# A change to a kernel

A Trainium2 kernel in Tile for eight cores. Each change is traced through the code before it is run; then its result is given, and at the end why.

## The inputs

From the reference program:

~~~python
D_MODEL = 2048
BATCH = 1
SEQ = 256
DEPTH = 1
HEAD_DIM = 128
N_HEADS_A = 8
N_HEADS_B = 8
D_A = N_HEADS_A * HEAD_DIM
D_B = N_HEADS_B * HEAD_DIM
D_MIX = D_A + D_B
IDX_HEADS = 16
IDX_DIM = 64
DSA_TOPK_MAX = 256
MOBA_BLOCK = 256
MOBA_TOPK_MAX = 3
DSA_Q_CHUNK = 64
MOBA_Q_CHUNK = 16
RMS_EPS = 1e-6
NEG_INF = -1e30
COL_WIDTHS = [D_A, D_A, D_A, D_A,
              IDX_HEADS * IDX_DIM, IDX_DIM, IDX_HEADS,
              D_B, D_B, D_B, D_B]
D_IN = sum(COL_WIDTHS)
COL_SPLITS = [int(s) for s in np.cumsum(COL_WIDTHS)[:-1]]
kernel_name = "hybrid_dsa_moba_adaln_block"
_drawn_inputs = setup_float32
def setup_float32(seed: int = 0) -> dict:
    key = jax.random.key(0)
    ks = jax.random.split(key, 12)
    nrm = jax.random.normal
    x = nrm(ks[0], (BATCH, SEQ, D_MODEL), jnp.float32)
    c = nrm(ks[1], (BATCH, D_MODEL), jnp.float32)
    w_ada = nrm(ks[2], (DEPTH, D_MODEL, 3 * D_MODEL), jnp.float32) * (0.5 * D_MODEL ** -0.5)
    b_ada = 0.01 * nrm(ks[3], (DEPTH, 3 * D_MODEL), jnp.float32)
    g_norm = 1.0 + 0.02 * nrm(ks[4], (DEPTH, D_MODEL), jnp.float32)
    w_in = nrm(ks[5], (DEPTH, D_MODEL, D_IN), jnp.float32) * D_MODEL ** -0.5
    q_norm_a = 1.0 + 0.02 * nrm(ks[6], (DEPTH, HEAD_DIM), jnp.float32)
    k_norm_a = 1.0 + 0.02 * nrm(ks[7], (DEPTH, HEAD_DIM), jnp.float32)
    k_norm_idx = 1.0 + 0.02 * nrm(ks[8], (DEPTH, IDX_DIM), jnp.float32)
    q_norm_b = 1.0 + 0.02 * nrm(ks[9], (DEPTH, HEAD_DIM), jnp.float32)
    k_norm_b = 1.0 + 0.02 * nrm(ks[10], (DEPTH, HEAD_DIM), jnp.float32)
    w_out = nrm(ks[11], (DEPTH, D_MIX, D_MODEL), jnp.float32) * D_MIX ** -0.5
    return {"x": x, "c": c, "w_ada": w_ada, "b_ada": b_ada, "g_norm": g_norm, "w_in": w_in,
            "q_norm_a": q_norm_a, "k_norm_a": k_norm_a, "k_norm_idx": k_norm_idx,
            "q_norm_b": q_norm_b, "k_norm_b": k_norm_b, "w_out": w_out}
def setup_float32(seed=0):
    import zlib
    import numpy as np
    out = dict(_drawn_inputs(seed))
    spreads = {}
    factors = {'b_ada': 7.178,
     'g_norm': 5.366,
     'q_norm_a': 8.0,
     'k_norm_a': 8.0,
     'k_norm_idx': 7.349,
     'q_norm_b': 8.0,
     'k_norm_b': 8.0}
    for name, (base, spread) in spreads.items():
        noise = np.random.default_rng([zlib.crc32(name.encode()), seed]).standard_normal(out[name].shape)
        drawn = base * np.exp(spread * noise) if base else spread * noise
        out[name] = __import__('jax').numpy.asarray(drawn.astype(out[name].dtype))
    for name, factor in factors.items():
        out[name] = (out[name] * factor).astype(out[name].dtype)
    return out
def setup_inputs():
    return {k: jnp.asarray(v).astype(jnp.bfloat16) for k, v in setup_float32(0).items()}
~~~

## The kernel

This version passes the check below.

~~~python
from concourse import mybir
import concourse.bass as bass
import numpy as np
BF = mybir.dt.bfloat16
F32 = mybir.dt.float32
F16 = mybir.dt.float16
AF = mybir.ActivationFunctionType
OP = mybir.AluOpType
AX = mybir.AxisListType
ALL = [list(range(8))]
M8 = ("core_a", "core_b", "hbm")
NEG = -1e30
def input_shard_spec():
    return {
        "x": (None, None, M8),
        "g_norm": (None, M8),
        "w_out": (None, None, M8),
    }
def _tables():
    h = np.arange(16)
    pc = np.zeros((8, 128, 12), np.float32)
    causal = np.zeros((8, 64, 128), np.float32)
    for j in range(8):
        pc[j, :, 0] = -(2.0 ** -(2 * (j % 4) + 1))
        pc[j, :, 1] = -(2.0 ** -(2 * (j % 4) + 2))
        pc[j, :, 2] = float(j < 4)
        pc[j, :, 3] = float(j >= 4)
        pc[j, 64 + h, 4 + (h // 2) % 4] = 1.0
        pc[j, 64 + h, 8 + (h // 8) * 2 + h % 2] = 1.0
        for u in range(2):
            for t in range(2):
                for i in range(16):
                    row = 128 * t + 16 * j + i
                    key = 128 * u + np.arange(128)
                    causal[j, 32 * u + 16 * t + i] = np.where(key <= row, 0.0, NEG)
    return pc, causal
def kernel(tc, ins, outs):
    nc = tc.nc
    out = outs[0]
    pc_np, causal_np = _tables()
    pc_d = nc.inline_tensor(pc_np, name="pct")
    causal_d = nc.inline_tensor(causal_np.astype(mybir.dt.np(BF)), name="causalt")
    SYNC = mybir.DependencyInfo(mybir.DependencyClass.Sync, mybir.DependencyReason.DATA)
    def after(a, b):
        tc.add_manual_dep(a.ins, b.ins.name, SYNC, reason="dma order")
    pid = nc.sync.partition_id()
    pida = nc.scalar.partition_id()
    w_in = ins["w_in"][0].rearrange("(k p) n -> p k n", p=128)
    w_idx = ins["w_in"][0].rearrange("(k t p) n -> p k t n", p=128, t=2)
    w_ada = ins["w_ada"][0].rearrange("(p k) n -> p k n", p=128)
    b_ada = ins["b_ada"]
    from contextlib import ExitStack
    ET = mybir.EngineType
    with ExitStack() as es:
        es.enter_context(tc.manual_schedule(engines={ET.PE, ET.Activation, ET.DVE, ET.SP}))
        sb = es.enter_context(tc.sbuf_pool(name="sb", bufs=1))
        pp = es.enter_context(tc.psum_pool(name="pp", bufs=8))
        def T(shape, dt, name):
            return sb.tile(shape, dt, name=name)
        def P(shape, dt=F32):
            return pp.tile(shape, dt, name="bank", tag="bank")
        def coll(name, dst, src, **kw):
            with tc.collective(replica_groups=ALL, shared_outs=[dst], sems=1, stream=name) as cc:
                inc = cc.remote_dma_broadcast_einops(dst, src, remote_sem=cc.sems[0], **kw)
                cc.wait_inc(cc.sems[0], inc, acquire=[dst])
        nc.scalar.preload_act_table_set("natural_log_exp_and_others")
        eps = T([128, 4], F32, "eps")
        nc.vector.memset(eps[:, 0:1], 1e-6)
        ones_bf = T([128, 512], BF, "ones_bf")
        nc.vector.memset(ones_bf[:], 1.0)
        ident_t = T([128, 128], F32, "ident")
        ident = ident_t[:]
        nc.vector.memset(ident, 1.0)
        nc.gpsimd.affine_select(out=ident, in_=ident, pattern=[[-1, 128]], compare_op=OP.is_equal, fill=0.0, base=0, channel_multiplier=1)
        ones_g = T([128, 128], F32, "ones_g")
        nc.vector.memset(ones_g[:], 1.0)
        rB = T([128, 128], BF, "rB")
        causal = T([128, 128], BF, "causal")
        ksq = T([128, 32], F32, "ksq")
        wl = T([128, 4, 32], F32, "wl")
        selp = T([128, 2, 128], F32, "selp")
        for z in (rB, causal, ksq, wl, selp):
            nc.vector.memset(z[:], 0.0)
        x_sb = T([128, 2, 256], BF, "x_sb")
        nc.scalar.dma_start(out=x_sb[:], in_=ins["x"][0].rearrange("(t p) n -> p t n", p=128))
        c_sb = T([128, 16], BF, "c_sb")
        nc.scalar.dma_start(out=c_sb[:], in_=ins["c"][0].rearrange("(p k) -> p k", p=128))
        ada = T([128, 2, 16, 256], BF, "ada")
        def load_ada(s, k0, k1):
            return nc.sync.dma_start(out=ada[:, s, k0:k1],
                                     in_=w_ada[:, k0:k1, bass.ds(pid * 256 + 2048 * s, 256)])
        load_ada(0, 0, 8)
        load_ada(0, 8, 12)
        ss = T([128, 2], F32, "ss")
        junk = T([128, 2, 256], F32, "junk")
        nc.scalar.activation(out=junk[:, 0], in_=x_sb[:, 0], func=AF.Square, accum_out=ss[:, 0:1])
        ss_op = nc.vector.scalar_tensor_tensor(out=junk[:, 1], in0=x_sb[:, 1], scalar=1.0, in1=x_sb[:, 1], op0=OP.mult, op1=OP.mult, accum_out=ss[:, 1:2])
        ssa = T([128, 8, 2], F32, "ssa")
        coll("X", ssa[:], ss[:], repeat="R p f -> S p R f")
        after(load_ada(0, 12, 16), ss_op)
        load_ada(1, 0, 8)
        pc = T([128, 12], F32, "pc")
        nc.sync.dma_start(out=pc[:], in_=pc_d[bass.ds(pid, 1)].rearrange("o p f -> p (o f)"))
        rA = T([4, 256], BF, "rA")
        nc.sync.dma_start(out=rA[0:3], in_=b_ada[0].rearrange("(s n) -> s n", s=3)[:, bass.ds(pid * 256, 256)])
        nc.sync.dma_start(out=rA[3:4], in_=ins["g_norm"][:, :])
        load_ada(1, 8, 16)
        widx = T([128, 2, 1104], BF, "widx")
        nc.sync.dma_start(out=widx[:], in_=w_idx[:, bass.ds(pid, 1), :, 4096:5200].rearrange("p o t n -> p (o t) n"))
        w4 = T([128, 4, 16, 256], BF, "w4")
        def load_w4(s, hf, k0=0, k1=8):
            k0, k1 = 8 * hf + k0, 8 * hf + k1
            return nc.sync.dma_start(
                out=w4[:, s, k0:k1],
                in_=w_in[:, k0:k1, bass.ds((pid // 4) * 4176 + pid * 256 + 1024 * s, 256)])
        load_w4(0, 0)
        for i, n in enumerate(["q_norm_a", "k_norm_a", "q_norm_b", "k_norm_b"]):
            nc.sync.dma_start(out=rB[i:i + 1], in_=ins[n][:, :])
        nc.sync.dma_start(out=rB[4:5, 0:64], in_=ins["k_norm_idx"][:, :])
        nc.sync.dma_start(out=causal[0:64], in_=causal_d[bass.ds(pid, 1)].rearrange("o p f -> p (o f)"))
        ident_bf = T([128, 128], BF, "ident_bf")
        nc.vector.tensor_copy(out=ident_bf[:], in_=ident)
        ss = T([128, 2], F32, "ss")
        junk = T([128, 256], F32, "junk")
        warm = P([128, 512])
        def heat(n):
            for _ in range(n):
                nc.tensor.matmul(warm[:], lhsT=ones_bf[:, 0:128], rhs=ones_bf[:], start=True, stop=True)
        dist = T([128, 2, 256], BF, "dist")
        nc.gpsimd.iota(dist[:], pattern=[[128, 2], [-1, 256]], base=0, channel_multiplier=1, allow_small_or_imprecise_dtypes=True)
        nc.gpsimd.affine_select(out=dist[:], in_=dist[:], pattern=[[128, 2], [-1, 256]], compare_op=OP.is_ge, fill=1e32, base=0, channel_multiplier=1)
        ce = T([128, 16], F32, "ce")
        nc.scalar.activation(out=ce[:], in_=c_sb[:], func=AF.Exp, scale=-1.0)
        nc.vector.tensor_scalar(out=ce[:], in0=ce[:], scalar1=1.0, scalar2=None, op0=OP.add)
        nc.vector.reciprocal(out=ce[:], in_=ce[:])
        cs = T([128, 16], F32, "cs")
        nc.vector.tensor_tensor(out=cs[:], in0=ce[:], in1=c_sb[:], op=OP.mult)
        chl = T([128, 16, 2], F16, "chl")
        nc.vector.tensor_copy(out=chl[:, :, 0], in_=cs[:])
        nc.vector.tensor_tensor(out=chl[:, :, 1], in0=cs[:], in1=chl[:, :, 0], op=OP.subtract)
        for u in range(2):
            nc.vector.tensor_reduce(out=selp[:, u, 32 * u:32 * u + 32], in_=ident.rearrange("p (b m) -> p m b", b=4), axis=AX.X, op=OP.add)
        aps = P([128, 2, 2, 2])
        def matvec(s, hf):
            for t in range(2):
                for k in range(8 * hf, 8 * hf + 8):
                    nc.tensor.matmul(aps[:, s, t], lhsT=ada[:, s, k, 128 * t:128 * t + 128], rhs=chl[:, k],
                                     start=(s == 0 and t == 0 and k == 0), stop=(k == 15), skip_group_check=True)
        matvec(0, 0)
        matvec(0, 1)
        sst = T([128, 2], F32, "sst")
        nc.vector.tensor_reduce(out=sst[:], in_=ssa[:].rearrange("p r t -> p t r"), axis=AX.X, op=OP.add)
        rstd = T([128, 2], F32, "rstd")
        nc.scalar.activation(out=rstd[:], in_=sst[:], func=AF.Ln, scale=1.0 / 2048, bias=eps[:, 0:1])
        nc.scalar.activation(out=rstd[:], in_=rstd[:], func=AF.Exp, scale=-0.5)
        xn = T([128, 2, 256], F32, "xn")
        for t in range(2):
            nc.vector.tensor_scalar(out=xn[:, t], in0=x_sb[:, t], scalar1=rstd[:, t:t + 1], scalar2=None, op0=OP.mult)
        xT = [P([128, 256]) for _ in range(2)]
        for t in range(2):
            for r in range(2):
                nc.tensor.transpose(xT[t][:, 128 * r:128 * r + 128], xn[:, r, 128 * t:128 * t + 128], ident)
        matvec(1, 0)
        vps = P([128, 2, 4], BF)
        for t in range(2):
            nc.tensor.transpose(vps[:, t], rA[:, 128 * t:128 * t + 128], ident_bf[0:4, 0:4])
        vec = T([128, 2, 4], F32, "vec")
        nc.vector.tensor_copy(out=vec[:], in_=vps[:])
        nc.vector.tensor_scalar(out=vec[:, :, 1], in0=vec[:, :, 1], scalar1=1.0, scalar2=None, op0=OP.add)
        bg1 = T([128, 2], F32, "bg1")
        nc.vector.tensor_tensor(out=bg1[:], in0=vec[:, :, 1], in1=vec[:, :, 3], op=OP.mult)
        shf = T([128, 2], F32, "shf")
        nc.vector.tensor_reduce(out=shf[:], in_=aps[:, 0], axis=AX.X, op=OP.add)
        nc.vector.tensor_tensor(out=shf[:], in0=shf[:], in1=vec[:, :, 0], op=OP.add)
        heat(2)
        matvec(1, 1)
        heat(3)
        gsc = T([128, 2], F32, "gsc")
        nc.vector.tensor_reduce(out=gsc[:], in_=aps[:, 1], axis=AX.X, op=OP.add)
        for t in range(2):
            nc.vector.tensor_scalar(out=gsc[:, t:t + 1], in0=gsc[:, t:t + 1], scalar1=vec[:, t, 3:4], scalar2=bg1[:, t:t + 1], op0=OP.mult, op1=OP.add)
        hi = T([128, 2, 256], F16, "hi")
        lo = T([128, 2, 256], F16, "lo")
        h32 = T([128, 2, 256], F32, "h32")
        nc.scalar.activation(out=hi[:, 0], in_=xT[0][:], func=AF.Identity, scale=gsc[:, 0:1], bias=shf[:, 0:1])
        nc.vector.tensor_scalar(out=hi[:, 1], in0=xT[1][:], scalar1=gsc[:, 1:2], scalar2=shf[:, 1:2], op0=OP.mult, op1=OP.add)
        nc.scalar.activation(out=h32[:, 0], in_=xT[0][:], func=AF.Identity, scale=gsc[:, 0:1], bias=shf[:, 0:1])
        nc.vector.tensor_scalar(out=h32[:, 1], in0=xT[1][:], scalar1=gsc[:, 1:2], scalar2=shf[:, 1:2], op0=OP.mult, op1=OP.add)
        hT = T([128, 8, 2, 256], F16, "hT")
        coll("H", hT[:].rearrange("p r t n -> p r (t n)"), hi[:].rearrange("p t n -> p (t n)"), repeat="R p f -> S p R f")
        for t in range(2):
            nc.vector.tensor_tensor(out=lo[:, t], in0=h32[:, t], in1=hi[:, t], op=OP.subtract)
        def part(ps, lw, passes=(0, 1)):
            for i in passes:
                for t in range(2):
                    nc.tensor.matmul(ps, lhsT=lw(t), rhs=(hi, lo)[i][:, t], start=(i == 0 and t == 0), stop=(i == 1 and t == 1))
        def spread(eng, dst, ps):
            o = dst.rearrange("p s (t i) -> p t s i", t=2)
            i_ = ps.rearrange("p (t s i) -> p t s i", t=2, s=8)
            if eng == 0:
                return nc.vector.tensor_copy(out=o, in_=i_)
            return nc.scalar.copy(out=o, in_=i_)
        sk = T([80, 8, 32], F32, "sk")
        kps = P([80, 256])
        klw = lambda t: widx[:, t, 1024:1104]
        qps = {(0, b): P([128, 256]) for b in range(2)}
        qlw = lambda g, b: lambda t: widx[:, t, 512 * g + 128 * b:512 * g + 128 * b + 128]
        part(kps[:], klw, (0,))
        for b in range(2):
            part(qps[0, b][:], qlw(0, b), (0,))
        part(kps[:], klw, (1,))
        spread(0, sk[:], kps[:])
        rk = T([80, 8, 32], F32, "rk")
        coll("K", rk[:], sk[:], rearrange="R p S f -> S p R f")
        rq, sqs = [], []
        for g in range(2):
            sqs.append(T([128, 8, 4, 32], F32, f"sq{g}"))
            rq.append(T([128, 8, 4, 32], F32, f"rq{g}"))
        def q_part(g, b):
            if (g, b) in qps:
                part(qps[g, b][:], qlw(g, b), (1,))
            else:
                qps[g, b] = P([128, 256])
                part(qps[g, b][:], qlw(g, b))
            return spread(1 - b % 2, sqs[g][:, :, b], qps[g, b][:])
        def q_send(g):
            coll(f"Q{g}", rq[g][:].rearrange("p r a b -> p r (a b)"), sqs[g][:].rearrange("p s a b -> p s (a b)"), rearrange="R p S f -> S p R f")
        for b in range(4):
            q0_evac = q_part(0, b)
        q_send(0)
        after(load_w4(0, 1, 0, 4), q0_evac)
        for b in range(3):
            q_part(1, b)
        kw = T([80, 32], F32, "kw")
        nc.vector.tensor_reduce(out=kw[:], in_=rk[:].rearrange("p r b -> p b r"), axis=AX.X, op=OP.add)
        nc.vector.tensor_tensor(out=ksq[0:64], in0=kw[0:64], in1=kw[0:64], op=OP.mult)
        nc.vector.tensor_tensor(out=wl[64:80], in0=kw[64:80].unsqueeze(1).broadcast_to([16, 4, 32]), in1=pc[64:80, 4:8].unsqueeze(2).broadcast_to([16, 4, 32]), op=OP.mult)
        q_evac = q_part(1, 3)
        q_send(1)
        def proj(s, ps, k0, k1, hs=(0, 1)):
            for h in hs:
                for k in range(k0, k1):
                    nc.tensor.matmul(ps[:, h], lhsT=w4[:, s, k, 128 * h:128 * h + 128], rhs=hT[:, k // 2, k % 2],
                                     start=(k == 0 and h == 0), stop=(k == 15), skip_group_check=True)
        def squares(s, ps):
            sq = T([128, 2, 256], BF, f"psq{s}")
            nc.scalar.activation(out=sq[:], in_=ps[:], func=AF.Square)
            return sq
        qproj = P([128, 2, 256])
        kproj = P([128, 2, 256])
        proj(0, qproj, 0, 3, (0,))
        kss = P([128, 32])
        nc.tensor.matmul(kss[:], lhsT=ones_g[:], rhs=ksq[:], start=True, stop=True)
        wvp = P([128, 4])
        nc.tensor.matmul(wvp[:], lhsT=wl[:].rearrange("p b r -> p (b r)"), rhs=pc[:, 8:12], start=True, stop=True)
        nps = P([128, 5])
        nc.tensor.matmul(nps[:], lhsT=rB[:], rhs=ident_bf[:, 0:5], start=True, stop=True)
        nv = T([128, 5], F32, "nv")
        nc.vector.tensor_copy(out=nv[:], in_=nps[:])
        gsel = T([128, 2], F32, "gsel")
        nc.vector.tensor_scalar(out=gsel[:], in0=nv[:, 0:2], scalar1=pc[:, 2:3], scalar2=None, op0=OP.mult)
        gsel2 = T([128, 2], F32, "gsel2")
        nc.vector.scalar_tensor_tensor(out=gsel2[:], in0=nv[:, 2:4], scalar=pc[:, 3:4], in1=gsel[:], op0=OP.mult, op1=OP.add)
        gqk = T([128, 1], F32, "gqk")
        nc.vector.scalar_tensor_tensor(out=gqk[:], in0=gsel2[:, 0:1], scalar=128.0 ** -0.5, in1=gsel2[:, 1:2], op0=OP.mult, op1=OP.mult)
        proj(0, qproj, 3, 8, (0,))
        kr = T([64, 32], F32, "kr")
        nc.scalar.activation(out=kr[:], in_=kss[0:64], func=AF.Ln, scale=1.0 / 64, bias=eps[0:64, 0:1])
        nc.scalar.activation(out=kr[:], in_=kr[:], func=AF.Exp, scale=-0.5)
        db = T([128, 2, 3, 128], BF, "db")
        for h in range(2):
            nc.scalar.mul(db[:, h, 0], dist[:, 0, 0:128], pc[:, h:h + 1])
            nc.scalar.mul(db[:, h, 1:3].rearrange("p u f -> p (u f)"), dist[:, 1], pc[:, h:h + 1])
        kn = T([128, 32], F32, "kn")
        nc.vector.scalar_tensor_tensor(out=kn[0:64], in0=kw[0:64], scalar=nv[0:64, 4:5], in1=kr[:], op0=OP.mult, op1=OP.mult)
        kn_op = nc.vector.tensor_copy(out=kn[64:128], in_=kn[0:64])
        kall = T([128, 8, 32], F32, "kall")
        coll("KN", kall[:], kn[:], repeat="R p f -> S p R f")
        wv = T([128, 4], F32, "wv")
        nc.vector.tensor_copy(out=wv[:], in_=wvp[:])
        wo = T([128, 16, 256], BF, "wo")
        w_out = ins["w_out"][0].rearrange("(k p) n -> p k n", p=128)
        after(load_w4(0, 1, 4, 8), kn_op)
        for s, hf in ((1, 0), (1, 1), (3, 0), (3, 1), (2, 0), (2, 1)):
            load_w4(s, hf)
        nc.sync.dma_start(out=wo[:, 0:4], in_=w_out[:, 0:4])
        proj(0, qproj, 0, 8, (1,))
        proj(0, qproj, 8, 12)
        kv = kall[:].rearrange("p r (t i) -> p t r i", t=2)
        score = P([128, 128])
        nc.tensor.matmul(score[:], lhsT=ident_bf[:], rhs=causal[:], start=True, stop=False, skip_group_check=True)
        qTs = []
        for g in range(2):
            qTs.append(T([128, 4, 32], F32, f"qT{g}"))
            nc.vector.tensor_reduce(out=qTs[g][:], in_=rq[g][:].rearrange("p r a b -> p a b r"), axis=AX.X, op=OP.add)
        for g in range(2):
            lgs = [P([128, 256]) for _ in range(2)]
            for e in range(2):
                nc.tensor.matmul(lgs[e][:].rearrange("p (t r i) -> p t r i", t=2, r=8),
                                 lhsT=qTs[g][64 * e:64 * e + 64].rearrange("p b r -> p (b r)"),
                                 rhs=kv[64 * e:64 * e + 64], start=True, stop=True)
            rl = T([128, 256], F32, f"rl{g}")
            nc.scalar.activation(out=rl[:], in_=lgs[0][:], func=AF.Relu)
            a1 = T([128, 256], F32, f"a1{g}")
            a2 = T([128, 256], F32, f"a2{g}")
            if g == 0:
                nc.vector.tensor_scalar(out=a1[:], in0=lgs[1][:], scalar1=0.0, scalar2=wv[:, 1:2], op0=OP.max, op1=OP.mult)
                nc.vector.scalar_tensor_tensor(out=a2[:], in0=rl[:], scalar=wv[:, 0:1], in1=a1[:], op0=OP.mult, op1=OP.add)
                a20 = a2
            else:
                rl1 = T([128, 256], F32, "rl11")
                nc.scalar.activation(out=rl1[:], in_=lgs[1][:], func=AF.Relu)
                nc.vector.scalar_tensor_tensor(out=a1[:], in0=rl[:], scalar=wv[:, 2:3], in1=a20[:], op0=OP.mult, op1=OP.add)
                nc.vector.scalar_tensor_tensor(out=a2[:], in0=rl1[:], scalar=wv[:, 3:4], in1=a1[:], op0=OP.mult, op1=OP.add)
        proj(0, qproj, 12, 16)
        qsq = squares(0, qproj)
        q16 = T([128, 2, 256], F16, "q16")
        nc.scalar.copy(out=q16[:], in_=qproj[:])
        def head_sum(a, last):
            for u in range(2):
                nc.tensor.matmul(score[:], lhsT=selp[:, u], rhs=a[:, 128 * u:128 * u + 128], start=False, stop=(last and u == 1), skip_group_check=True)
        proj(1, kproj, 0, 6, (0,))
        head_sum(a2, True)
        proj(1, kproj, 6, 8, (0,))
        wk = T([64, 128], F32, "wk")
        tk = T([64, 64], F32, "tk")
        for i in range(8):
            src = score if i == 0 else wk
            nc.vector.max(out=tk[:, 8 * i:8 * i + 8], in_=src[0:64])
            if i < 7:
                nc.vector.match_replace(out=wk[:], in_to_replace=tk[:, 8 * i:8 * i + 8], in_values=src[0:64], imm_value=-3e38)
        tks = T([64, 64], F32, "tks")
        nc.vector.tensor_copy(out=tks[0:32], in_=tk[32:64])
        nc.vector.tensor_copy(out=tks[32:64], in_=tk[0:32])
        tm = T([64, 64], F32, "tm")
        nc.vector.tensor_tensor(out=tm[:], in0=tk[:], in1=tks[:, ::-1], op=OP.max)
        th = T([64, 1], F32, "th")
        nc.vector.tensor_reduce(out=th[:], in_=tm[:], axis=AX.X, op=OP.min)
        mk = T([64, 128], BF, "mk")
        mk_op = nc.vector.tensor_scalar(out=mk[:], in0=score[0:64], scalar1=th[:], scalar2=NEG, op0=OP.is_lt, op1=OP.mult)
        ma = T([128, 4, 128], BF, "ma")
        coll("M", ma[:], mk[:], repeat="R (a i) f -> S (R i) a f", sizes={"a": 4})
        after(nc.sync.dma_start(out=wo[:, 4:16], in_=w_out[:, 4:16]), mk_op)
        adag = T([128, 16, 256], BF, "adag")
        for hf in range(2):
            nc.sync.dma_start(out=adag[:, 8 * hf:8 * hf + 8], in_=w_ada[:, 8 * hf:8 * hf + 8, bass.ds(pid * 256 + 4096, 256)])
        proj(1, kproj, 0, 8, (1,))
        rqp = P([128, 2, 2])
        for t in range(2):
            for h in range(2):
                nc.tensor.matmul(rqp[:, t, h:h + 1], lhsT=qsq[:, h, 128 * t:128 * t + 128], rhs=ones_bf[:, 0:1],
                                 start=(t == 0 and h == 0), stop=True, skip_group_check=True)
        rqn = T([128, 2, 2], F32, "rqn")
        nc.scalar.activation(out=rqn[:], in_=rqp[:], func=AF.Ln, scale=1.0 / 128, bias=eps[:, 0:1])
        nc.scalar.activation(out=rqn[:], in_=rqn[:], func=AF.Exp, scale=-0.5)
        proj(1, kproj, 8, 16)
        ksq2 = squares(1, kproj)
        kraw = T([128, 2, 256], F32, "kraw")
        nc.scalar.mul(kraw[:], kproj[:], gqk[:])
        zps = [P([128, 256]) for _ in range(2)]
        ze = T([128, 2, 256], F32, "ze")
        zs = T([128, 2, 256], F32, "zs")
        def zproj(h, k0, k1):
            for k in range(k0, k1):
                nc.tensor.matmul(zps[h][:], lhsT=w4[:, 3, k, 128 * h:128 * h + 128], rhs=hT[:, k // 2, k % 2],
                                 start=(k == 0), stop=(k == 15))
        zproj(0, 0, 6)
        ssp = P([128, 2, 256])
        nc.tensor.matmul(ssp[:], lhsT=ones_bf[:, 0:128], rhs=ksq2[:], start=True, stop=True)
        kr2 = T([128, 2, 256], F32, "kr2")
        nc.scalar.activation(out=kr2[:], in_=ssp[:], func=AF.Ln, scale=1.0 / 128, bias=eps[:, 0:1])
        nc.scalar.activation(out=kr2[:], in_=kr2[:], func=AF.Exp, scale=-0.5)
        k16 = T([128, 2, 256], F16, "k16")
        nc.vector.tensor_tensor(out=k16[:], in0=kraw[:], in1=kr2[:], op=OP.mult)
        zproj(0, 6, 16)
        zproj(1, 0, 8)
        def silu_z(h, steps):
            e = ze[:, h]
            if 0 in steps:
                nc.vector.tensor_scalar(out=e, in0=zps[h][:], scalar1=-40.0, scalar2=None, op0=OP.max)
                nc.scalar.activation(out=e, in_=e, func=AF.Exp, scale=-1.0)
            if 1 in steps:
                nc.scalar.activation(out=e, in_=e, func=AF.Ln, bias=1.0)
            if 2 in steps:
                nc.scalar.activation(out=e, in_=e, func=AF.Exp, scale=-1.0)
        vps2 = [P([128, 256]) for _ in range(2)]
        def vproj(t, k0, k1):
            for k in range(k0, k1):
                nc.tensor.matmul(vps2[t][:], lhsT=hT[:, k // 2, k % 2, 128 * t:128 * t + 128], rhs=w4[:, 2, k],
                                 start=(k == 0), stop=(k == 15))
        v = T([128, 2, 256], BF, "v")
        qk = []
        for t in range(2):
            ps = P([128, 2, 128 * (t + 1)])
            for h in range(2):
                nc.tensor.matmul(ps[:, h], lhsT=q16[:, h, 128 * t:128 * t + 128], rhs=k16[:, h, 0:128 * (t + 1)],
                                 start=(h == 0), stop=True, skip_group_check=True)
            qk.append(ps)
        zproj(1, 8, 16)
        B, S = [], []
        nms = []
        def scores(t):
            b = T([128, 2, t + 1, 128], BF, f"bias{t}")
            for h in range(2):
                nc.vector.scalar_tensor_tensor(
                    out=b[:, h], in0=ma[:, 1::2] if t else ma[:, 0:1], scalar=pc[:, 2:3],
                    in1=db[:, h, t:2 * t + 1], op0=OP.mult, op1=OP.add)
            B.append(b)
            sc = T([128, 2, 128 * (t + 1)], F32, f"sc{t}")
            for h in range(2):
                nc.vector.scalar_tensor_tensor(out=sc[:, h], in0=qk[t][:, h], scalar=rqn[:, t, h:h + 1],
                                               in1=B[t][:, h].rearrange("p u f -> p (u f)"), op0=OP.mult, op1=OP.add)
            S.append(sc)
            nms.append(T([128, 2], F32, f"nm{t}"))
            nc.vector.tensor_reduce(out=nms[t][:], in_=sc[:], axis=AX.X, op=OP.max, negate=True)
        silu_z(0, (0, 1, 2))
        scores(0)
        silu_z(1, (0, 1))
        scores(1)
        pr, dgs, ys, ls = [], [], [], []
        for t in range(2):
            n = 128 * (t + 1)
            p = T([128, 2, n], BF, f"p{t}")
            l = T([128, 2], F32, f"l{t}")
            for h in range(2):
                nc.scalar.activation(out=p[:, h], in_=S[t][:, h], func=AF.Exp, bias=nms[t][:, h:h + 1], accum_out=l[:, h:h + 1])
            pr.append(p)
            ls.append(l)
            if t == 0:
                silu_z(1, (2,))
        for t in range(2):
            dgs.append(T([128, 2, 128], BF, f"dg{t}"))
        def inv(t):
            rl = T([128, 2], F32, f"rl_{t}")
            nc.vector.reciprocal(out=rl[:], in_=ls[t][:])
            return rl
        def diag(t, h, rl):
            nc.vector.tensor_scalar(out=dgs[t][:, h], in0=ident, scalar1=rl[:, h:h + 1], scalar2=None, op0=OP.mult)
        rl0 = inv(0)
        for h in range(2):
            diag(0, h, rl0)
        for h in range(2):
            nc.vector.tensor_tensor(out=zs[:, h], in0=zps[h][:], in1=ze[:, h], op=OP.mult)
        def transp(t):
            pT = T([128, 2, t + 1, 128], BF, f"pT{t}")
            ptps = [P([128, t + 1, 128]) for _ in range(2)]
            for h in range(2):
                for u in range(t + 1):
                    nc.tensor.matmul(ptps[h][:, u], lhsT=pr[t][:, h, 128 * u:128 * u + 128], rhs=dgs[t][:, h], start=True, stop=True)
            nc.vector.tensor_copy(out=pT[:, 0], in_=ptps[0][:])
            if t == 0:
                nc.vector.tensor_copy(out=pT[:, 1], in_=ptps[1][:])
            else:
                nc.scalar.copy(out=pT[:, 1], in_=ptps[1][:])
            return pT
        def values(t, pT):
            op_ = P([128, 2, 128])
            for h in range(2):
                for u in range(t + 1):
                    nc.tensor.matmul(op_[:, h], lhsT=v[:, u, 128 * h:128 * h + 128], rhs=pT[:, h, u], start=(u == 0), stop=(u == t))
            y = T([128, 2, 128], BF, f"y{t}")
            nc.vector.tensor_tensor(out=y[:], in0=op_[:], in1=zs[:, :, 128 * t:128 * t + 128], op=OP.mult)
            ya = T([128, 8, 2, 128], BF, f"ya{t}")
            coll(f"Y{t}", ya[:].rearrange("p r a b -> p r (a b)"), y[:].rearrange("p a b -> p (a b)"), repeat="R p f -> S p R f")
            ys.append(ya)
        gps = P([128, 2, 2])
        def gate_part(t):
            for k in range(16):
                nc.tensor.matmul(gps[:, t], lhsT=adag[:, k, 128 * t:128 * t + 128], rhs=chl[:, k],
                                 start=(k == 0 and t == 0), stop=(k == 15), skip_group_check=True)
        vproj(0, 0, 16)
        nc.scalar.copy(out=v[:, 0], in_=vps2[0][:])
        pT0 = transp(0)
        vproj(1, 0, 5)
        rl1 = inv(1)
        diag(1, 0, rl1)
        values(0, pT0)
        diag(1, 1, rl1)
        vproj(1, 5, 10)
        pT1 = transp(1)
        vproj(1, 10, 16)
        nc.scalar.copy(out=v[:, 1], in_=vps2[1][:])
        gate_part(0)
        gate_part(1)
        gcol = T([128, 2], F32, "gcol")
        nc.vector.tensor_reduce(out=gcol[:], in_=gps[:], axis=AX.X, op=OP.add)
        nc.vector.tensor_tensor(out=gcol[:], in0=gcol[:], in1=vec[:, :, 2], op=OP.add)
        values(1, pT1)
        gcb = T([128, 2], BF, "gcb")
        nc.vector.tensor_copy(out=gcb[:], in_=gcol[:])
        gcl = T([128, 2], F32, "gcl")
        nc.vector.tensor_tensor(out=gcl[:], in0=gcol[:], in1=gcb[:], op=OP.subtract)
        gd = T([128, 2, 2, 128], BF, "gd")
        for i in range(2):
            nc.vector.tensor_scalar(out=gd[:, 0, i], in0=ident, scalar1=gcol[:, i:i + 1], scalar2=None, op0=OP.mult)
            nc.scalar.activation(out=gd[:, 1, i], in_=ident, func=AF.Identity, scale=gcl[:, i:i + 1])
        gate = T([128, 256], F32, "gate")
        ogs = []
        for t in range(2):
            ops = [P([128, 128]) for _ in range(2)]
            for c in range(2):
                for k in range(16):
                    nc.tensor.matmul(ops[c][:], lhsT=ys[t][:, k // 2, k % 2], rhs=wo[:, k, 128 * c:128 * c + 128], start=(k == 0), stop=(k == 15))
                if t == 0 and c == 0:
                    gbp = P([128, 256])
                    for i in range(2):
                        nc.tensor.matmul(gbp[:], lhsT=ones_bf[:, 0:128], rhs=gd[:, i].rearrange("p a b -> p (a b)"), start=(i == 0), stop=(i == 1))
                    nc.scalar.copy(out=gate[:], in_=gbp[:])
            gy = T([128, 256], F32, f"gy{t}")
            og = T([128, 8, 256], BF, f"og{t}")
            for c in range(2):
                o = T([128, 128], BF, f"o{t}{c}")
                cs_ = slice(128 * c, 128 * c + 128)
                nc.vector.tensor_tensor(out=gy[:, cs_], in0=ops[c][:], in1=gate[:, cs_], op=OP.mult)
                o_op = nc.vector.tensor_tensor(out=o[:], in0=gy[:, cs_], in1=x_sb[:, t, cs_], op=OP.add)
                coll(f"O{t}{c}", og[:, :, cs_], o[:], repeat="R p f -> S p R f")
            ogs.append(og)
        for t in range(2):
            st = nc.sync.dma_start(out=out[0, 128 * t:128 * t + 128, :], in_=ogs[t][:].rearrange("p r f -> p (r f)"))
            if t == 0:
                after(st, o_op)
~~~

## The check

Each version is built for the chip and then run in the instruction-level simulator with its race detector on. The run must end, and the outputs must be finite and agree with the reference within bounds. A version can fail by a data race, a semaphore race, a deadlock, NaN or inf, wrong values, a read of memory that it has not written, or a refusal by the build. The simulator fills memory that was never written with NaN and refuses most reads of bytes that still belong to an earlier tile. Tile gives a tile its slot at its first write; tiles of one tag take their slots in the order in which the code first writes them, while other ready work may be reordered; a deadlock over slots is found when the kernel is built. The race detector takes semaphore waits and drains, with what follows from them, as order. Queue order serves between TensorE's matmuls and transposes, except in the row-tile case below; on another engine it does not order a compute instruction's write after an earlier compute instruction's read, whatever the distance. It also counts as data races, when nothing orders them, two engines on one PSUM bank and 32-partition quadrant, reads included; two matmuls from different row tiles of one tiling mode into one bank and quadrant; and two Pool instructions in which different Q7 cores both read or both write the same 16 partitions, the cores being counted from each operand's start partition. A wait on an engine's compute instruction covers its earlier compute instructions. Most reads of SBUF or PSUM bytes last written under another tensor's name are refused, padding included.

## Change 1, to the kernel above

~~~diff
--- before.py
+++ after.py
@@ -340,10 +340,12 @@
         mk_op = nc.vector.tensor_scalar(out=mk[:], in0=score[0:64], scalar1=th[:], scalar2=NEG, op0=OP.is_lt, op1=OP.mult)
         ma = T([128, 4, 128], BF, "ma")
         coll("M", ma[:], mk[:], repeat="R (a i) f -> S (R i) a f", sizes={"a": 4})
-        after(nc.sync.dma_start(out=wo[:, 4:16], in_=w_out[:, 4:16]), mk_op)
         adag = T([128, 16, 256], BF, "adag")
         for hf in range(2):
-            nc.sync.dma_start(out=adag[:, 8 * hf:8 * hf + 8], in_=w_ada[:, 8 * hf:8 * hf + 8, bass.ds(pid * 256 + 4096, 256)])
+            ld = nc.sync.dma_start(out=adag[:, 8 * hf:8 * hf + 8], in_=w_ada[:, 8 * hf:8 * hf + 8, bass.ds(pid * 256 + 4096, 256)])
+            if hf == 0:
+                after(ld, mk_op)
+        nc.sync.dma_start(out=wo[:, 4:12], in_=w_out[:, 4:12])
         proj(1, kproj, 0, 8, (1,))
         rqp = P([128, 2, 2])
         for t in range(2):
@@ -377,12 +379,11 @@
         def silu_z(h, steps):
             e = ze[:, h]
             if 0 in steps:
-                nc.vector.tensor_scalar(out=e, in0=zps[h][:], scalar1=-40.0, scalar2=None, op0=OP.max)
+                nc.gpsimd.tensor_scalar(out=e, in0=zps[h][:], scalar1=-40.0, scalar2=None, op0=OP.max)
                 nc.scalar.activation(out=e, in_=e, func=AF.Exp, scale=-1.0)
-            if 1 in steps:
                 nc.scalar.activation(out=e, in_=e, func=AF.Ln, bias=1.0)
-            if 2 in steps:
                 nc.scalar.activation(out=e, in_=e, func=AF.Exp, scale=-1.0)
+                nc.gpsimd.tensor_tensor(out=zs[:, h], in0=zps[h][:], in1=e, op=OP.mult)
         vps2 = [P([128, 256]) for _ in range(2)]
         def vproj(t, k0, k1):
             for k in range(k0, k1):
@@ -399,59 +400,54 @@
         zproj(1, 8, 16)
         B, S = [], []
         nms = []
-        def scores(t):
+        def bias(t):
             b = T([128, 2, t + 1, 128], BF, f"bias{t}")
-            for h in range(2):
-                nc.vector.scalar_tensor_tensor(
-                    out=b[:, h], in0=ma[:, 1::2] if t else ma[:, 0:1], scalar=pc[:, 2:3],
-                    in1=db[:, h, t:2 * t + 1], op0=OP.mult, op1=OP.add)
+            nc.vector.scalar_tensor_tensor(
+                out=b[:], in0=(ma[:, 1::2] if t else ma[:, 0:1]).unsqueeze(1).broadcast_to([128, 2, t + 1, 128]),
+                scalar=pc[:, 2:3], in1=db[:, :, t:2 * t + 1], op0=OP.mult, op1=OP.add)
             B.append(b)
-            sc = T([128, 2, 128 * (t + 1)], F32, f"sc{t}")
-            for h in range(2):
-                nc.vector.scalar_tensor_tensor(out=sc[:, h], in0=qk[t][:, h], scalar=rqn[:, t, h:h + 1],
-                                               in1=B[t][:, h].rearrange("p u f -> p (u f)"), op0=OP.mult, op1=OP.add)
-            S.append(sc)
+            S.append(T([128, 2, 128 * (t + 1)], F32, f"sc{t}"))
+        def scores(t, h):
+            nc.vector.scalar_tensor_tensor(out=S[t][:, h], in0=qk[t][:, h], scalar=rqn[:, t, h:h + 1],
+                                           in1=B[t][:, h].rearrange("p u f -> p (u f)"), op0=OP.mult, op1=OP.add)
+        def rowmax(t):
             nms.append(T([128, 2], F32, f"nm{t}"))
-            nc.vector.tensor_reduce(out=nms[t][:], in_=sc[:], axis=AX.X, op=OP.max, negate=True)
-        silu_z(0, (0, 1, 2))
-        scores(0)
-        silu_z(1, (0, 1))
-        scores(1)
-        pr, dgs, ys, ls = [], [], [], []
-        for t in range(2):
-            n = 128 * (t + 1)
-            p = T([128, 2, n], BF, f"p{t}")
+            nc.vector.tensor_reduce(out=nms[t][:], in_=S[t][:], axis=AX.X, op=OP.max, negate=True)
+        pr, dgs, ys, ls, y_ops = [], [], [], [], []
+        for t in range(2):
+            dgs.append(T([128, 2, 128], BF, f"dg{t}"))
+        def exps(t):
+            p = T([128, 2, 128 * (t + 1)], BF, f"p{t}")
             l = T([128, 2], F32, f"l{t}")
             for h in range(2):
                 nc.scalar.activation(out=p[:, h], in_=S[t][:, h], func=AF.Exp, bias=nms[t][:, h:h + 1], accum_out=l[:, h:h + 1])
             pr.append(p)
             ls.append(l)
-            if t == 0:
-                silu_z(1, (2,))
-        for t in range(2):
-            dgs.append(T([128, 2, 128], BF, f"dg{t}"))
         def inv(t):
             rl = T([128, 2], F32, f"rl_{t}")
             nc.vector.reciprocal(out=rl[:], in_=ls[t][:])
-            return rl
-        def diag(t, h, rl):
-            nc.vector.tensor_scalar(out=dgs[t][:, h], in0=ident, scalar1=rl[:, h:h + 1], scalar2=None, op0=OP.mult)
-        rl0 = inv(0)
-        for h in range(2):
-            diag(0, h, rl0)
-        for h in range(2):
-            nc.vector.tensor_tensor(out=zs[:, h], in0=zps[h][:], in1=ze[:, h], op=OP.mult)
+            for h in range(2):
+                nc.vector.tensor_scalar(out=dgs[t][:, h], in0=ident, scalar1=rl[:, h:h + 1], scalar2=None, op0=OP.mult)
+        silu_z(0, (0,))
+        bias(0)
+        scores(0, 0)
+        scores(0, 1)
+        rowmax(0)
+        exps(0)
+        silu_z(1, (0,))
+        bias(1)
+        scores(1, 0)
+        inv(0)
+        scores(1, 1)
+        rowmax(1)
         def transp(t):
             pT = T([128, 2, t + 1, 128], BF, f"pT{t}")
             ptps = [P([128, t + 1, 128]) for _ in range(2)]
             for h in range(2):
                 for u in range(t + 1):
                     nc.tensor.matmul(ptps[h][:, u], lhsT=pr[t][:, h, 128 * u:128 * u + 128], rhs=dgs[t][:, h], start=True, stop=True)
-            nc.vector.tensor_copy(out=pT[:, 0], in_=ptps[0][:])
-            if t == 0:
-                nc.vector.tensor_copy(out=pT[:, 1], in_=ptps[1][:])
-            else:
-                nc.scalar.copy(out=pT[:, 1], in_=ptps[1][:])
+            (nc.vector.tensor_copy if t else nc.scalar.copy)(out=pT[:, 0], in_=ptps[0][:])
+            nc.scalar.copy(out=pT[:, 1], in_=ptps[1][:])
             return pT
         def values(t, pT):
             op_ = P([128, 2, 128])
@@ -459,7 +455,7 @@
                 for u in range(t + 1):
                     nc.tensor.matmul(op_[:, h], lhsT=v[:, u, 128 * h:128 * h + 128], rhs=pT[:, h, u], start=(u == 0), stop=(u == t))
             y = T([128, 2, 128], BF, f"y{t}")
-            nc.vector.tensor_tensor(out=y[:], in0=op_[:], in1=zs[:, :, 128 * t:128 * t + 128], op=OP.mult)
+            y_ops.append(nc.vector.tensor_tensor(out=y[:], in0=op_[:], in1=zs[:, :, 128 * t:128 * t + 128], op=OP.mult))
             ya = T([128, 8, 2, 128], BF, f"ya{t}")
             coll(f"Y{t}", ya[:].rearrange("p r a b -> p r (a b)"), y[:].rearrange("p a b -> p (a b)"), repeat="R p f -> S p R f")
             ys.append(ya)
@@ -469,23 +465,22 @@
                 nc.tensor.matmul(gps[:, t], lhsT=adag[:, k, 128 * t:128 * t + 128], rhs=chl[:, k],
                                  start=(k == 0 and t == 0), stop=(k == 15), skip_group_check=True)
         vproj(0, 0, 16)
+        pT0 = transp(0)
         nc.scalar.copy(out=v[:, 0], in_=vps2[0][:])
-        pT0 = transp(0)
+        exps(1)
         vproj(1, 0, 5)
-        rl1 = inv(1)
-        diag(1, 0, rl1)
         values(0, pT0)
-        diag(1, 1, rl1)
-        vproj(1, 5, 10)
+        after(nc.sync.dma_start(out=wo[:, 12:16], in_=w_out[:, 12:16]), y_ops[0])
+        inv(1)
+        vproj(1, 5, 16)
+        nc.scalar.copy(out=v[:, 1], in_=vps2[1][:])
         pT1 = transp(1)
-        vproj(1, 10, 16)
-        nc.scalar.copy(out=v[:, 1], in_=vps2[1][:])
         gate_part(0)
+        values(1, pT1)
         gate_part(1)
         gcol = T([128, 2], F32, "gcol")
         nc.vector.tensor_reduce(out=gcol[:], in_=gps[:], axis=AX.X, op=OP.add)
         nc.vector.tensor_tensor(out=gcol[:], in0=gcol[:], in1=vec[:, :, 2], op=OP.add)
-        values(1, pT1)
         gcb = T([128, 2], BF, "gcb")
         nc.vector.tensor_copy(out=gcb[:], in_=gcol[:])
         gcl = T([128, 2], F32, "gcl")
@@ -498,10 +493,10 @@
         ogs = []
         for t in range(2):
             ops = [P([128, 128]) for _ in range(2)]
-            for c in range(2):
-                for k in range(16):
+            for c, k0, k1 in ((0, 0, 12), (1, 0, 12), (0, 12, 16), (1, 12, 16)) if t == 0 else ((0, 0, 16), (1, 0, 16)):
+                for k in range(k0, k1):
                     nc.tensor.matmul(ops[c][:], lhsT=ys[t][:, k // 2, k % 2], rhs=wo[:, k, 128 * c:128 * c + 128], start=(k == 0), stop=(k == 15))
-                if t == 0 and c == 0:
+                if t == 0 and c == 1 and k0 == 0:
                     gbp = P([128, 256])
                     for i in range(2):
                         nc.tensor.matmul(gbp[:], lhsT=ones_bf[:, 0:128], rhs=gd[:, i].rearrange("p a b -> p (a b)"), start=(i == 0), stop=(i == 1))
~~~

### Trace

1. The diff, hunk by hunk.
   - Loads: `adag` halves are issued before `wo[:, 4:12]`; `after(..., mk_op)` moves to the first `adag` half; `wo[:, 12:16]` is split off.
   - `silu_z`: the clamp moves from `nc.vector` to `nc.gpsimd`; steps 1 and 2 merge into step 0; a Pool multiply writes `zs[:, h]` from `zps[h]` and `ze[:, h]`.
   - `scores` splits into `bias(t)` (one broadcast instruction for two heads), `scores(t, h)` and `rowmax(t)`.
   - `exps(t)` and `inv(t)` are formed; `inv` also writes `dgs[t]`; the vector `zs` multiplies go away.
   - `transp`: for t=0 both copies are on ScalarE; for t=1 they are one on VectorE and one on ScalarE.
   - `values`: the `y` instruction is kept in `y_ops`.
   - Schedule: `transp(0)` comes before the `v[:, 0]` copy, `exps(1)` comes later, `values(1, pT1)` comes between the two gate parts, and the `wo[:, 12:16]` load follows `y_ops[0]`.
   - Output loop: for t=0 the k range is 0..12 for both columns, then 12..16 for both; `gbp` comes after the second piece.

2. Loads. Is every row of `wo` written before it is read? `wo[:, 0:4]` is loaded earlier and unchanged, `wo[:, 4:12]` here, and `wo[:, 12:16]` after `values(0, pT0)`. Together they cover k = 0..15 once each, with no overlap. The reads are in the output loop, traced after all three. Tile adds the dependencies between load and matmul from the tile accesses. `adag` is one tile in two halves, k 0..7 and 8..15, read by `gate_part` later. The `after` edge names `ld`, which is the first half when `hf == 0`. The second half and `wo[:, 4:12]` need no data from `mk_op`. This closes.

3. `silu_z`, first line: `nc.gpsimd.tensor_scalar(out=e, in0=zps[h][:], scalar1=-40.0, ...)`. Which memory does each operand live in? `e = ze[:, h]`, with `ze = T([128, 2, 256], F32, "ze")`, so it comes from `sb`, which is SBUF. `zps = [P([128, 256]) for _ in range(2)]`, and `P` takes `pp.tile(...)`, with `pp = es.enter_context(tc.psum_pool(name="pp", bufs=8))`. So `in0` is a PSUM tile. It is the output of `zproj`, a TensorE matmul, which can only land in PSUM. The operand is therefore a PSUM bank read by GpSimd.

4. Is that legal? The Trainium skill's PSUM page states that GpSimd can neither read nor write PSUM, and that an operation there with a PSUM operand fails the compiler's verifier with a message that GPSIMD instructions cannot access PSUM. No copy to SBUF stands between `zproj` and this line: `zps[h]` is passed directly. Could the instruction be moved to another engine? It is written as `nc.gpsimd`, not `nc.any`, so the engine is fixed. The calls `silu_z(0, (0,))` and `silu_z(1, (0,))` have `0 in steps` true, so the line is traced at h=0 and again at h=1.

5. The second Pool instruction is `nc.gpsimd.tensor_tensor(out=zs[:, h], in0=zps[h][:], in1=e, op=OP.mult)`. Its `in0` is the same PSUM tile, so it breaks the same rule. Four instructions in all are affected: two per h. This does not depend on timing or data, so it is present on every schedule. The finding stands at building the kernel.

6. `bias(t)`. Are the shapes equal? For t=0, `ma[:, 0:1]` is [128, 1, 128], and unsqueezed and broadcast it is [128, 2, 1, 128]; `db[:, :, 0:1]` is [128, 2, 1, 128]; `b` is [128, 2, 1, 128]. For t=1, `ma[:, 1::2]` picks blocks 1 and 3, giving [128, 2, 128], broadcast to [128, 2, 2, 128]; `db[:, :, 1:3]` is [128, 2, 2, 128]. The broadcast adds a step of 0 on a source, after the partition dim, so dim 0 still steps one row. Each pattern has three dims after the partition. The values per head match the old two instructions. This closes on shapes and values.

7. `scores(t, h)` and `rowmax(t)`. `S[t]` is allocated in `bias(t)`, first written by `scores(t, 0)` and then `scores(t, 1)`, and `rowmax(t)` reads both heads after both. For t=1, `inv(0)` lies between the two heads and touches only `rl_0`, `ls[0]`, `dgs[0]` and `ident`. `B[t]` is indexed by t, and `bias(0)` is called before `bias(1)`, so the append order agrees.

8. `exps` and `inv`. `exps(0)` appends `pr[0]` and `ls[0]`; `inv(0)` follows. `exps(1)` runs after `transp(0)` and before `inv(1)`, so `ls[1]` exists; `nms[1]` comes from `rowmax(1)` earlier. `dgs` holds two tiles before the first `inv`. `transp(1)` reads `pr[1]` and `dgs[1]`, both written by then. On ScalarE, `exps(1)` depends on VectorE's `rowmax(1)`, which waits on `qk[1]` and on `ma`, not on any later ScalarE work. No cycle is seen.

9. PSUM slots. The first-write order in the tail is vps2[0], two `ptps`, vps2[1], `op_`, two `ptps`, `gps`, `op_`, then `ops` twice, `gbp`, and at t=1 `ops` twice again. Only `gps` moves ahead of... the second `op_`? The old code also ran both gate parts before `values(1, pT1)`, so `gps` was already ahead; what moves is `gate_part(1)`, to after `op_`, and it writes the open `gps` bank, which needs no new slot. In that bank the only `start` is at k=0, t=0, so t=1 finds clear bits and overwrites. `op_` is another bank. This closes.

10. The output loop at t=0. Pieces: (0, 0..11), (1, 0..11), `gbp`, (0, 12..15), (1, 12..15). `ops[0]` and `ops[1]` are separate tiles, hence separate banks, so interleaving two open groups does not clear either one's bits. `start` is at k=0 only and `stop` at k=15 only. The `gbp` condition `t == 0 and c == 1 and k0 == 0` is met once for t=0 and never for t=1. `gate` is written before the `gy` reads. This closes.

11. Weighing. The loads, shapes, score split and output loop hold. The clamp and the multiply on `nc.gpsimd` read `zps[h]`, which comes from the PSUM pool, and the engine has no PSUM access. That is a static operand violation, met when the instruction is built or verified, ahead of any simulated race or value. The forecast is a refusal by the build.

Verdict before the run: the build refuses it (chance of passing: 2 in 100).

### Result

The version was refused by the build.

~~~text
ValueError: I-620 (InstTensorScalarPtr): ins[0], tensor 'bank_566', is in PSUM, which the Pool engine (nc.gpsimd) cannot read or write, and the compiler refuses it. Issue this instruction on nc.vector or nc.scalar, or give it a tensor in SBUF
~~~

## Trying a fix

Steps 3 to 5 found this fault. I-620 is the `nc.gpsimd.tensor_scalar` clamp, and ins[0] `bank_566` is its `zps[h]`. The multiply's `in0` breaks the same rule. VectorE should clamp into `zs[:, h]` in SBUF, from which Pool can still multiply.

~~~diff
--- before.py
+++ after.py
@@ -380,9 +380,9 @@
             e = ze[:, h]
             if 0 in steps:
-                nc.gpsimd.tensor_scalar(out=e, in0=zps[h][:], scalar1=-40.0, scalar2=None, op0=OP.max)
-                nc.scalar.activation(out=e, in_=e, func=AF.Exp, scale=-1.0)
+                nc.vector.tensor_scalar(out=zs[:, h], in0=zps[h][:], scalar1=-40.0, scalar2=None, op0=OP.max)
+                nc.scalar.activation(out=e, in_=zs[:, h], func=AF.Exp, scale=-1.0)
                 nc.scalar.activation(out=e, in_=e, func=AF.Ln, bias=1.0)
                 nc.scalar.activation(out=e, in_=e, func=AF.Exp, scale=-1.0)
-                nc.gpsimd.tensor_tensor(out=zs[:, h], in0=zps[h][:], in1=e, op=OP.mult)
+                nc.gpsimd.tensor_tensor(out=zs[:, h], in0=zs[:, h], in1=e, op=OP.mult)
         vps2 = [P([128, 256]) for _ in range(2)]
         def vproj(t, k0, k1):
~~~

No Pool operand is left in PSUM, and `zps[h]` is free after its clamp. No tile is added. Below -40 the product uses -40 instead of z, and both are almost zero after the sigmoid. The in-place multiply covers the same elements on the same cores. A second fault could lie in the three-free-dimension `scalar_tensor_tensor` of `bias(1)` or in the new order over the eight banks; neither shows one on recounting. Chance of passing: 82 in 100.

The patched version was refused by the build.

~~~text
AssertionError: scalar_tensor_tensor: in0 lowers to [[512, 128], [0, 2], [256, 2], [1, 128]], which has 3 free dimensions of more than one element; the compiler back end takes at most two besides the partition dimension (contiguous dimensions merge: slice or rearrange the operand so that they do, or issue one scalar_tensor_tensor per outer index) (the compiler back end: "ScalarTensorTensor instruction requires 2D or 3D inputs")
~~~

### A second try, on top of the first

The first fault is gone; the run shows another that it hid. The message names in0 of a `scalar_tensor_tensor` with free dimensions [0, 2], [256, 2] and [1, 128]. That is `bias(1)`: `ma[:, 1::2]` steps 256 over two blocks, and the change's `unsqueeze(1).broadcast_to` puts the two heads before them. Step 0 and step 256 cannot merge, so three remain where two are allowed; step 6 of the trace counted them without this limit. In `bias(0)` the block dimension has one element, so two remain. The old loop over h also had two. A repair must drop one dimension at t=1. Looping over the key block u keeps one broadcast for both heads, and leaves t=0 at one instruction. The block index is t + 2u in `ma` and t + u in `db`. Every other `scalar_tensor_tensor` has at most two.

~~~diff
--- before.py
+++ after.py
@@ -403,7 +403,8 @@
         def bias(t):
             b = T([128, 2, t + 1, 128], BF, f"bias{t}")
-            nc.vector.scalar_tensor_tensor(
-                out=b[:], in0=(ma[:, 1::2] if t else ma[:, 0:1]).unsqueeze(1).broadcast_to([128, 2, t + 1, 128]),
-                scalar=pc[:, 2:3], in1=db[:, :, t:2 * t + 1], op0=OP.mult, op1=OP.add)
+            for u in range(t + 1):
+                nc.vector.scalar_tensor_tensor(
+                    out=b[:, :, u], in0=ma[:, t + 2 * u].unsqueeze(1).broadcast_to([128, 2, 128]),
+                    scalar=pc[:, 2:3], in1=db[:, :, t + u], op0=OP.mult, op1=OP.add)
             B.append(b)
             S.append(T([128, 2, 128 * (t + 1)], F32, f"sc{t}"))
~~~

Each instruction now has free dimensions 2 and 128 on all three operands. At t=0 it takes `ma` block 0 with `db` block 0; at t=1, blocks 1 and 3 with `db` blocks 1 and 2, as before. One VectorE instruction is added and no space. What remains is the new order of slots, the Pool multiply and the late load of `wo[:, 12:16]`. None shows a cycle on recounting. Chance of passing: 84 in 100.

The patched version passed the check.

The run confirms that both build refusals are gone and the values agree; the patched version was not run on a chip. The patch cures both faults. It gives up the clamp on Pool and the single `bias(1)` instruction; the multiply stays on Pool. In the first forecast, "neither shows one on recounting" is false: the in0 of `bias(1)` has three free dimensions, which the second message refuses.

## Why change 1 failed

Two rules decide the case. The first is in the first message and on the Trainium skill's PSUM page: GpSimd can neither read nor write PSUM. Before the change the clamp and the multiply were on `nc.vector`, which may read PSUM. The patched clamp still does so and writes `zs[:, h]`, so both inputs of the Pool multiply lie in SBUF.

The second rule is in the second message: an operand of `scalar_tensor_tensor` may keep at most two free dimensions of more than one element once contiguous ones have merged. A broadcast dimension counts too, although its step is 0. The loop over h had protected the old `bias` lines, because each instruction took one head. The first refusal hid this one.

Taking z as at least -40 in the product as well changes it only where z is below -40; there both products are almost zero.

On a chip. The build refuses this version, so no program exists and nothing reaches a chip.

The trace in hindsight. Steps 3 and 4 decided the first refusal: `zps` is a `psum_pool` tile, and the engine is fixed by `nc.gpsimd`. Step 5 counts rightly: "Four instructions in all are affected: two per h" holds, since `silu_z(0, (0,))` and `silu_z(1, (0,))` each issue the Pool clamp and the Pool multiply on `zps[h]`.

Step 6 has the shapes and values right and counts "three dims after the partition", but it closes without asking how many of them `scalar_tensor_tensor` accepts. At t=1 that count was the second refusal. So step 11 is wrong where it lets the shapes hold: that of the in0 of `bias(1)` was refused.

To carry over. When an instruction is moved to `nc.gpsimd`, trace each operand to the pool that made its tile; if one comes from a PSUM pool, leave the instruction on VectorE or ScalarE, or let one of them bring an input to SBUF first. When a loop is folded into one broadcast instruction, count the free dimensions that remain after merging against what that instruction accepts.
